# A change to a kernel

A Trainium2 kernel in Tile for eight cores. Each change is traced through the code before it is run; then its result is given, and at the end why.

## The inputs

From the reference program:

~~~python
D_MODEL = 2048
BATCH = 1
SEQ = 256
DEPTH = 1
CHUNK = 128
A_GROUPS = 8
A_WIDTH = 1024
A_GROUP_DIM = A_WIDTH // A_GROUPS
B_HEADS = 8
B_HEAD_DIM = 128
B_WIDTH = B_HEADS * B_HEAD_DIM
Q_BLOCK = 128
N_EXPERTS = 32
TOP_K = 4
D_EXPERT = 512
SWIGLU_LIMIT = 7.0
SWIGLU_ALPHA = 1.702
DEEPNORM_ALPHA = (2.0 * DEPTH) ** 0.25
DEEPNORM_BETA = (8.0 * DEPTH) ** -0.25
LN_EPS = 1e-5
NEG_INF = -1e30
IN_SPLITS = (A_WIDTH, 2 * A_WIDTH, 2 * A_WIDTH + B_WIDTH, 2 * A_WIDTH + 2 * B_WIDTH,
             2 * A_WIDTH + 3 * B_WIDTH, 2 * A_WIDTH + 3 * B_WIDTH + B_HEADS,
             2 * A_WIDTH + 3 * B_WIDTH + B_HEADS + D_MODEL)
IN_COLS = 2 * A_WIDTH + 3 * B_WIDTH + B_HEADS + 2 * D_MODEL
kernel_name = "hybrid_sgu_fox_moe_deepnorm_adaln"
_drawn_inputs = setup_float32
def setup_float32(seed: int = 0) -> dict:
    key = jax.random.key(0)
    ks = jax.random.split(key, 24)
    L, D, E, F = DEPTH, D_MODEL, N_EXPERTS, D_EXPERT
    def nrm(k, shape, scale):
        return jax.random.normal(k, shape, jnp.float32) * scale
    tril = jnp.tril(jnp.ones((CHUNK, CHUNK), jnp.float32))
    return {
        "x": nrm(ks[0], (BATCH, SEQ, D), 1.0),
        "c": nrm(ks[1], (BATCH, D), 1.0),
        "w_ada": nrm(ks[2], (L, D, 6 * D), 0.1 * D ** -0.5),
        "b_ada": nrm(ks[3], (L, 6 * D), 0.02),
        "w_in": nrm(ks[4], (L, D, IN_COLS), D ** -0.5),
        "b_f": 2.0 + nrm(ks[5], (L, B_HEADS), 0.5),
        "sgu_ln_g": 1.0 + nrm(ks[6], (L, A_GROUPS, A_GROUP_DIM), 0.02),
        "spatial_w": tril * nrm(ks[7], (L, A_GROUPS, CHUNK, CHUNK), CHUNK ** -0.5),
        "spatial_b": 1.0 + nrm(ks[8], (L, A_GROUPS, CHUNK), 0.02),
        "w_proj_a": nrm(ks[9], (L, A_WIDTH, D), A_WIDTH ** -0.5),
        "w_proj_b": nrm(ks[10], (L, B_WIDTH, D), B_WIDTH ** -0.5),
        "w_o": nrm(ks[11], (L, D, D), DEEPNORM_BETA * D ** -0.5),
        "ln1_g": 1.0 + nrm(ks[12], (L, D), 0.02),
        "ln1_b": nrm(ks[13], (L, D), 0.02),
        "router_w": nrm(ks[14], (L, D, E), D ** -0.5),
        "router_b": nrm(ks[15], (L, E), 0.01),
        "w_gate": nrm(ks[16], (L, E, D, F), D ** -0.5),
        "b_gate": nrm(ks[17], (L, E, F), 0.02),
        "w_up": nrm(ks[18], (L, E, D, F), D ** -0.5),
        "b_up": nrm(ks[19], (L, E, F), 0.02),
        "w_down": nrm(ks[20], (L, E, F, D), DEEPNORM_BETA * F ** -0.5),
        "b_down": nrm(ks[21], (L, E, D), 0.02),
        "ln2_g": 1.0 + nrm(ks[22], (L, D), 0.02),
        "ln2_b": nrm(ks[23], (L, D), 0.02),
    }
def setup_float32(seed=0):
    import zlib
    import numpy as np
    out = dict(_drawn_inputs(seed))
    spreads = {}
    factors = {'sgu_ln_g': 5.105,
     'spatial_b': 7.315,
     'router_b': 2.717,
     'b_gate': 8.0,
     'b_up': 8.0,
     'b_down': 6.401,
     'ln2_g': 2.831,
     'ln2_b': 2.879}
    for name, (base, spread) in spreads.items():
        noise = np.random.default_rng([zlib.crc32(name.encode()), seed]).standard_normal(out[name].shape)
        drawn = base * np.exp(spread * noise) if base else spread * noise
        out[name] = __import__('jax').numpy.asarray(drawn.astype(out[name].dtype))
    for name, factor in factors.items():
        out[name] = (out[name] * factor).astype(out[name].dtype)
    return out
def setup_inputs():
    return {k: jnp.asarray(v).astype(jnp.bfloat16) for k, v in setup_float32(0).items()}
~~~

## The kernel

This version passes the check below. Parts that the changes do not touch are left out, as marked.

~~~python
import contextlib
from concourse import mybir
import concourse.bass as bass
AX = ("core_a", "core_b", "hbm")
BF = mybir.dt.bfloat16
F32 = mybir.dt.float32
ALU = mybir.AluOpType
ACT = mybir.ActivationFunctionType
XAX = mybir.AxisListType.X
GROUPS = [list(range(8))]
ALPHA = 2.0 ** 0.25
EPS = 1e-5
C = 128
def input_shard_spec():
    return {
        "b_f": (None, AX),
        "sgu_ln_g": (None, AX, None),
        "spatial_w": (None, AX, None, None),
        "spatial_b": (None, AX, None),
        "w_proj_a": (None, None, AX),
        "w_proj_b": (None, None, AX),
        "w_o": (None, None, AX),
        "router_w": (None, AX, None),
        "w_gate": (None, AX, None, None),
        "b_gate": (None, AX, None),
        "w_up": (None, AX, None, None),
        "b_up": (None, AX, None),
        "w_down": (None, AX, None, None),
    }
def kernel(tc, ins, outs):
    nc = tc.nc
    V, A, G, T = nc.vector, nc.scalar, nc.gpsimd, nc.tensor
# ... lines 33 to 37 left out
    def load(dst, src, depth=None):
        depth = depth or depth_now[0]
        i = nc.sync.dma_start(out=dst, in_=src)
        if len(hist) >= depth:
            tc.add_manual_dep(
                i.ins, hist[-depth].ins.name,
                mybir.DependencyInfo(mybir.DependencyClass.Sync, mybir.DependencyReason.DATA),
                reason="keep the DMA queue shallow")
        hist.append(i)
        return i
    def small(dst, src):
        nc.sync.dma_start(out=dst, in_=src)
    with contextlib.ExitStack() as es:
        wp = es.enter_context(tc.sbuf_pool(name="wts", bufs=14))
        mp = es.enter_context(tc.sbuf_pool(name="mid", bufs=5))
        sp0 = es.enter_context(tc.sbuf_pool(name="one", bufs=1))
        pp = es.enter_context(tc.psum_pool(name="ps", bufs=8))
        es.enter_context(tc.manual_schedule(engines={mybir.EngineType.PE}))
        shared = {"t2": 4, "t1": 8, "o": 2, "keep": 1, "lnv": 1}
        tags = {}
        for n_ in ("th2", "g2n", "t1", "yT", "sq", "gg", "uu", "tg", "y2", "S", "SC"):
            tags[n_] = "t2"
        for n_ in ("vg", "uT", "yab", "ymix", "nlb", "pe0", "pe1", "mo", "yb", "yo", "fo", "P", "PT", "act", "o3", "snd"):
            tags[n_] = "t1"
        for n_ in ("condb", "gate", "o"):
            tags[n_] = "o"
        tags["axo"] = tags["x1a"] = "keep"
        tags["lnv"] = "lnv"
        class sp:
            @staticmethod
            def tile(shape, dt, name):
                tag = tags.get(name)
                if tag:
                    return sp0.tile(shape, dt, name=name, tag=tag, bufs=shared[tag])
                return sp0.tile(shape, dt, name=name)
        def bank(dt=F32):
            return pp.tile([128, 512 if dt == F32 else 1024], dt, name="bank", tag="bank")
        def wtile(shape, name):
            return wp.tile(shape, BF, name=name, tag="w")
        def mtile(shape, name):
            return mp.tile(shape, BF, name=name, tag="m")
        def ada_src(j):
            return ins["w_ada"][0, :, bass.ds(pid_sp * 256 + j * 2048, 256)].rearrange("(k p) f -> p k f", p=128)
        def win_src(col, n):
            return ins["w_in"][0, :, bass.ds(col, n)].rearrange("(k p) f -> p k f", p=128)
        def parts(dst, src, n=16, p=4):
            for i in range(p):
                load(dst[:, i * n // p:(i + 1) * n // p], src[:, i * n // p:(i + 1) * n // p])
        vecc = sp.tile([16, 128], BF, name="vecc")
        small(vecc[:], ins["c"][0, :].rearrange("(k p) -> k p", p=128))
        x = mtile([128, 2, 2048], "x")
        for tt in range(2):
            for h in range(2):
                load(x[:, tt, h * 1024:(h + 1) * 1024], ins["x"][0, tt * 128:(tt + 1) * 128, h * 1024:(h + 1) * 1024])
        bada = sp.tile([6, 256], BF, name="bada")
        small(bada[:], ins["b_ada"][0, :].rearrange("(j r) -> j r", j=6)[:, bass.ds(pid_sp * 256, 256)])
        ada = [None] * 6
        def load_ada(j):
            ada[j] = wtile([128, 16, 256], "ada%d" % j)
            parts(ada[j], ada_src(j))
        load_ada(0)
        load_ada(1)
        wg = []
        def load_g(ab):
            wg.append(wtile([128, 16, 256], "wg%d" % ab))
            parts(wg[ab], win_src(pid_sp * 256 + (5128, 7176)[ab], 256))
        load_g(0)
        wvf = wtile([128, 16, 129], "wvf")
        load(wvf[:, :, 128:129], win_src(pid_sp + 5120, 1))
        parts(wvf[:, :, 0:128], win_src(pid_sp * 128 + 4096, 128), p=2)
        bft = sp.tile([128, 1], BF, name="bft")
        small(bft[:], ins["b_f"][0, :].partition_broadcast(128))
        wkq = wtile([128, 2, 16, 128], "wkq")
        parts(wkq[:, 0], win_src(pid_sp * 128 + 3072, 128), p=2)
        parts(wkq[:, 1], win_src(pid_sp * 128 + 2048, 128), p=2)
        wau = wtile([128, 2, 16, 128], "wau")
        parts(wau[:, 0], win_src(pid_sp * 128 + 1024, 128), p=2)
        sw = sp.tile([128, 128], BF, name="sw")
        small(sw[:], ins["spatial_w"][0, 0])
        sb = sp.tile([128, 128], BF, name="sb")
        small(sb[:], ins["spatial_b"][0, 0].partition_broadcast(128))
        parts(wau[:, 1], win_src(pid_sp * 128, 128), p=2)
        vecs = sp.tile([65, 128], BF, name="vecs")
        small(vecs[0:16, :], ins["ln1_g"][0, :].rearrange("(k p) -> k p", p=128))
        small(vecs[16:32, :], ins["ln1_b"][0, :].rearrange("(k p) -> k p", p=128))
        small(vecs[32:48, :], ins["b_gate"][0].rearrange("e (f p) -> (e f) p", p=128))
        small(vecs[48:64, :], ins["b_up"][0].rearrange("e (f p) -> (e f) p", p=128))
        small(vecs[64:65, :], ins["sgu_ln_g"][0])
        load_g(1)
        wpr = wtile([128, 2, 8, 256], "wpr")
        parts(wpr[:, 1], ins["w_proj_b"][0].rearrange("(k p) f -> p k f", p=128), 8, 2)
        parts(wpr[:, 0], ins["w_proj_a"][0].rearrange("(k p) f -> p k f", p=128), 8, 2)
        rw = sp.tile([128, 2, 32], BF, name="rw")
        small(rw[:], ins["router_w"][0].rearrange("(m p) e -> p m e", p=128))
        rb = sp.tile([128, 32], BF, name="rb")
        small(rb[:], ins["router_b"][0].partition_broadcast(128))
        wo = wtile([128, 16, 256], "wo")
        parts(wo, ins["w_o"][0].rearrange("(k p) f -> p k f", p=128))
        for j in (2, 4, 3, 5):
            load_ada(j)
        bd = sp.tile([128, 512], BF, name="bd")
        for n in range(4):
            small(bd[32 * n:32 * n + 32, :], ins["b_down"][0, :, n * 512:(n + 1) * 512])
        def load_lnv(which):
            t = sp.tile([128, 2, 512], BF, name="lnv")
            for i, nm in enumerate((which + "_g", which + "_b")):
                small(t[:, i, :], ins[nm][0, :].rearrange("(c f) -> c f", c=4).unsqueeze(1).to_broadcast([4, 32, 512]))
            return t
        xT = mtile([128, 16, 256], "xT")
# ... lines 147 to 149 left out
        modf = sp.tile([128, 8, 2, 2], F32, name="modf")
        ABf = sp.tile([128, 8, 4], F32, name="ABf")
        abf = sp.tile([128, 8, 64], F32, name="abf")
        g2c = sp.tile([128, 8, 2], F32, name="g2c")
        lpf = sp.tile([128, 8, 70], F32, name="lpf")
        ident2 = sp.tile([128, 2, 256], BF, name="ident2")
        V.memset(ident2[:], 0.0)
        for tt in range(2):
            G.affine_select(out=ident2[:, tt, :], in_=ident2[:, tt, :], pattern=[[-1, 256]],
                            compare_op=ALU.not_equal, fill=1.0, base=tt * 128, channel_multiplier=1)
        ident = ident2[:, 0, 0:128]
        onesf = sp.tile([128, 128], F32, name="onesf")
        V.memset(onesf[:], 1.0)
        onesb = sp.tile([128, 128], BF, name="onesb")
# ... lines 164 to 168 left out
        U = sp.tile([128, 128], F32, name="U")
        G.affine_select(out=U[:], in_=onesf[:], pattern=[[1, 128]], compare_op=ALU.is_ge, fill=0.0,
                        base=0, channel_multiplier=-1)
        Ub = sp.tile([128, 128], BF, name="Ub")
        G.affine_select(out=Ub[:], in_=onesb[:], pattern=[[1, 128]], compare_op=ALU.is_ge, fill=0.0,
                        base=0, channel_multiplier=-1)
        Us = sp.tile([128, 128], BF, name="Us")
        G.affine_select(out=Us[:], in_=onesb[:], pattern=[[1, 128]], compare_op=ALU.is_gt, fill=0.0,
                        base=0, channel_multiplier=-1)
        Mneg = sp.tile([128, 128], BF, name="Mneg")
# ... lines 179 to 181 left out
        iof = sp.tile([128, C], F32, name="iof")
        G.iota(iof[:], pattern=[[1, C]], base=1, channel_multiplier=0, allow_small_or_imprecise_dtypes=True)
        epsr = sp.tile([1, 3], F32, name="epsr")
        V.memset(epsr[:], 0.0)
        V.memset(epsr[:, 1:2], EPS)
        nhalf = sp.tile([128, 2], F32, name="nhalf")
        V.memset(nhalf[:], -0.5)
        def rsqrt(dst, v, n):
            V.tensor_scalar(dst, v, EPS, None, ALU.add)
            G.tensor_tensor(dst, dst, nhalf[:, 0:n], ALU.pow)
        pv = bank(BF)
        T.transpose(pv[:, 0:16], vecc[:], ident[0:16, 0:16])
        cT_ = sp.tile([128, 16], F32, name="cT_")
        V.tensor_copy(cT_[:], pv[:, 0:16])
        th = sp.tile([128, 16], F32, name="th")
        A.activation(th[:], cT_[:], ACT.Tanh, scale=0.5)
        c2 = sp.tile([128, 16], F32, name="c2")
        V.tensor_scalar(c2[:], cT_[:], 0.5, None, ALU.mult)
        cond = sp.tile([128, 16], BF, name="cond")
# ... lines 201 to 212 left out
        bTt = sp.tile([128, 12], F32, name="bTt")
        V.tensor_copy(bTt[:], pvb[:, 0:12])
        bT = bTt[:].rearrange("p (m j) -> p j m", m=2)
        def mod_cols(pm, c, j):
            for m in range(2):
                for k in range(16):
                    T.matmul(pm[:, 2 * c + m:2 * c + m + 1], lhsT=ada[j][:, k, m * 128:(m + 1) * 128],
                             rhs=cond[:, k:k + 1], start=(k == 0), stop=(k == 15))
# ... lines 221 to 223 left out
        mod = sp.tile([128, 2, 2], F32, name="mod")
# ... lines 225 to 230 left out
        def warm(ap, n):
            pw_ = bank()
            for i in range(n):
                T.matmul(pw_[:, 0:256], lhsT=ident, rhs=ap, start=(i == 0), stop=(i == n - 1))
# ... lines 235 to 242 left out
        axo = sp.tile([128, 2, 256], F32, name="axo")
        vg = sp.tile([128, 2, 128], F32, name="vg")
        vb = sp.tile([128, 2, 128], BF, name="vb")
        fx = sp.tile([128, 2], F32, name="fx")
        def ztok(w, n):
            pz = bank()
            for tt in range(2):
                for k in range(16):
                    T.matmul(pz[:, tt * n:(tt + 1) * n], lhsT=hT[:, k, tt * 128:(tt + 1) * 128], rhs=w[:, k, :],
                             start=(k == 0), stop=(k == 15))
            return pz[:, 0:2 * n].rearrange("p (a f) -> p a f", a=2)
        def zT(w, cols, pz=None, off=0):
            pz = pz or bank()
            for i in range(off, off + cols // 128):
                for k in range(16):
                    T.matmul(pz[:, i * 256:(i + 1) * 256], lhsT=w[:, k, i * 128:(i + 1) * 128], rhs=hT[:, k, :],
                             start=(k == 0), stop=(k == 15))
            return pz
        qT = sp.tile([128, 256], BF, name="qT")
        kT = sp.tile([128, 256], BF, name="kT")
        uT = sp.tile([128, 256], F32, name="uT")
# ... lines 264 to 267 left out
        nab = sp.tile([128, 2], F32, name="nab")
        V.scalar_tensor_tensor(nab[:], fx[:], -1.0, fx[:], ALU.mult, ALU.min)
        en = sp.tile([128, 2], F32, name="en")
        A.activation(en[:], nab[:], ACT.Exp)
        ln = sp.tile([128, 2], F32, name="ln")
        A.activation(ln[:], en[:], ACT.Ln, bias=1.0)
        mn = sp.tile([128, 2], F32, name="mn")
        V.tensor_scalar(mn[:], fx[:], 0.0, None, ALU.min)
        nlf = sp.tile([128, 2], F32, name="nlf")
        V.tensor_tensor(nlf[:], ln[:], mn[:], ALU.subtract)
        nlb = sp.tile([128, 2, 128], F32, name="nlb")
        for tt in range(2):
# ... lines 280 to 294 left out
        P = sp.tile([128, 3, 128], BF, name="P")
        for qb, (pb, n) in enumerate(((ps, 128), (ps1, 256))):
            nmx = sp.tile([128, 1], F32, name="nmx%d" % qb)
            V.tensor_reduce(nmx[:], pb[:, 0:n], XAX, ALU.max, negate=True)
            pe = sp.tile([128, 256], F32, name="pe%d" % qb)
            sm = sp.tile([128, 1], F32, name="sm%d" % qb)
            A.activation(pe[:, 0:n], pb[:, 0:n], ACT.Exp, bias=nmx[:], accum_out=sm[:])
            ri = sp.tile([128, 1], F32, name="ri%d" % qb)
            V.reciprocal(ri[:], sm[:])
            V.tensor_scalar(P[:, qb:2 * qb + 1, :].rearrange("p a t -> p (a t)"), pe[:, 0:n], ri[:], None, ALU.mult)
        gate = sp.tile([128, 2, 2, 256], F32, name="gate")
        def gates(ab, pz):
            th2 = sp.tile([128, 512], F32, name="th2")
            A.activation(th2[:], pz[:], ACT.Tanh, scale=0.5)
            V.tensor_scalar(gate[:, ab].rearrange("p m t -> p (m t)"), th2[:], 0.5, 0.5, ALU.mult, ALU.add)
# ... lines 310 to 313 left out
        vT = sp.tile([128, 65], F32, name="vT")
        V.tensor_copy(vT[:], pv[:, 0:65])
        yab = sp.tile([128, 2, 256], BF, name="yab")
        vn = sp.tile([128, 2, 128], BF, name="vn")
        for tt in range(2):
            st = sp.tile([128, 6], F32, name="st%d" % tt)
            V.bn_stats(st[:], vg[:, tt, :])
            mv = sp.tile([128, 2], F32, name="mv%d" % tt)
            V.bn_aggr(mv[:], st[:])
            rs = sp.tile([128, 1], F32, name="rs%d" % tt)
# ... lines 324 to 327 left out
        wT = sp.tile([128, 128], BF, name="wT")
# ... lines 329 to 332 left out
        PT = sp.tile([128, 3, 128], BF, name="PT")
# ... lines 334 to 345 left out
        for tt in range(2):
            T.matmul(pmix[:, tt * 128:(tt + 1) * 128], lhsT=vn[:, tt, :], rhs=wT[:], start=True, stop=True)
        ymix = sp.tile([128, 2, 128], F32, name="ymix")
        for tt in range(2):
# ... lines 350 to 356 left out
        mo = sp.tile([128, 2, 256], BF, name="mo")
        pps = [bank() for m in range(2)]
        def proj(ab, m):
            for g in range(8):
                T.matmul(pps[m][:, ab * 256:(ab + 1) * 256], lhsT=wpr[:, ab, g, m * 128:(m + 1) * 128],
                         rhs=yabf[:, ab, g, :], start=(g == 0), stop=(g == 7))
        proj(1, 0)
        proj(1, 1)
        for m in range(2):
            proj(0, m)
            t1 = sp.tile([128, 2, 256], F32, name="t1")
# ... lines 368 to 371 left out
        yT = sp.tile([128, 2, 256], F32, name="yT")
        lp = sp.tile([128, 2, 35], F32, name="lp")
        yb = sp.tile([128, 2, 256], BF, name="yb")
        yo = sp.tile([128, 2, 2, 128], BF, name="yo")
        pmo = [bank() for m in range(2)]
        pm2 = bank()
        lno = sp.tile([128, 2, 2], F32, name="lno")
        V.tensor_copy(lno[:], vT[:, 0:32].rearrange("p (a k) -> p a k", a=2)[:, :, bass.ds(pid_v * 2, 2)])
        def mix(m, mk):
            for r in range(8):
                T.matmul(pmo[m][:, 0:256], lhsT=wo[:, 2 * r + mk, m * 128:(m + 1) * 128], rhs=mg[:, mk, r, :],
                         start=(mk == 0 and r == 0), stop=(mk == 1 and r == 7))
        def evac(m):
            V.scalar_tensor_tensor(yT[:, m, :], pmo[m][:, 0:256], g1[:, m:m + 1], axo[:, m, :], ALU.mult, ALU.add)
            V.tensor_copy(yb[:, m, :], yT[:, m, :])
        def send_y(m):
            pyt = bank(BF)
            for tt in range(2):
                T.transpose(pyt[:, tt * 128:(tt + 1) * 128], yb[:, m, tt * 128:(tt + 1) * 128], ident)
            V.tensor_copy(yo[:, m].rearrange("p a t -> p (a t)"), pyt[:, 0:256])
            for tt in range(2):
                sq = sp.tile([128, 128], BF, name="sq%d%d" % (m, tt))
                A.activation(sq[:], pyt[:, tt * 128:(tt + 1) * 128], ACT.Square, accum_out=lp[:, tt, 33 + m:34 + m])
            sem = (s4b, s4c)[m]
            i = cc.remote_dma_broadcast_einops(yf[:, m].rearrange("p r a j -> p r (a j)"), yo[:, m].rearrange("p a t -> p (a t)"),
                                               remote_sem=sem, repeat="R p f -> S p R f")
            cc.wait_inc(sem, i, acquire=[yf[:, m]])
# ... lines 399 to 403 left out
        g1 = sp.tile([128, 2], F32, name="g1")
# ... lines 405 to 409 left out
        sc2 = sp.tile([128, 2], F32, name="sc2")
        V.scalar_tensor_tensor(sc2[:], pm2[:, 4:6], 1.0, bT[:, 4, :], ALU.add, ALU.add)
        AB = sp.tile([128, 2, 2], F32, name="AB")
        V.tensor_tensor(AB[:], lno[:], sc2[:].unsqueeze(1).to_broadcast([128, 2, 2]), ALU.mult)
        abrw = sp.tile([128, 2, 2, 32], F32, name="abrw")
        arw = sp.tile([128, 2, 33], F32, name="arw")
# ... lines 416 to 420 left out
        for tt in range(2):
# ... lines 422 to 425 left out
        i1 = cc.remote_dma_broadcast_einops(lpf[:], lp[:].rearrange("p a f -> p (a f)"), remote_sem=s4a, repeat="R p f -> S p R f")
        cc.wait_inc(s4a, i1, acquire=[lpf[:]])
        mod_cols(pm2, 1, 3)
        V.tensor_tensor(AB[:, 1, :], AB[:, 1, :], pm2[:, 2:4], ALU.add)
# ... lines 430 to 436 left out
        abp = sp.tile([128, 64], F32, name="abp")
# ... lines 438 to 440 left out
        inc += cc.remote_dma_broadcast_einops(ABf[:], AB[:].rearrange("p a m -> p (a m)"),
                                              remote_sem=s1b, repeat="R p f -> S p R f")
        cc.wait_inc(s1b, inc, acquire=[ABf[:], abf[:]])
        first.close()
        wgt, wut, wdt = {}, {}, {}
        for e in range(4):
            depth_now[0] = 4 if e == 0 else 6
            for nm, d in (("w_gate", wgt), ("w_up", wut)):
                src = ins[nm][0, e].rearrange("(k p) f -> p k f", p=128)
                d[e] = []
                for h in range(2):
                    t = wtile([128, 8, 512], "%s%d%d" % (nm, e, h))
                    parts(t, src[:, 8 * h:8 * h + 8], 8)
                    d[e].append(t)
            src = ins["w_down"][0, e].rearrange("(k p) f -> p k f", p=128)
            wdt[e] = []
            for h in range(2):
                t = wtile([128, 2, 4, 512], "w_down%d%d" % (e, h))
                for j in range(2):
                    n = 2 * h + j
                    if (e, n) == (3, 3):
                        for c0 in (0, 256):
                            load(t[:, j, :, c0:c0 + 256], src[:, :, n * 512 + c0:n * 512 + c0 + 256])
                    else:
                        parts(t[:, j], src[:, :, n * 512:(n + 1) * 512], 4, 2)
                wdt[e].append(t)
        lnv1 = load_lnv("ln1")
        tot = sp.tile([128, 2, 35], F32, name="tot")
        V.tensor_reduce(tot[:].rearrange("p a f -> p (a f)"), lpf[:].rearrange("p r f -> p f r"), XAX, ALU.add)
        mu = sp.tile([128, 2], F32, name="mu")
        V.tensor_scalar(mu[:], tot[:, :, 32], 1.0 / 2048, None, ALU.mult)
        nmu = sp.tile([128, 2], F32, name="nmu")
        V.tensor_scalar(nmu[:], tot[:, :, 32], -1.0 / 2048, None, ALU.mult)
        m2 = sp.tile([128, 2], F32, name="m2")
        V.tensor_tensor(m2[:], mu[:], mu[:], ALU.mult)
        var = sp.tile([128, 2], F32, name="var")
        V.scalar_tensor_tensor(var[:], tot[:, :, 33], 1.0 / 2048, m2[:], ALU.mult, ALU.subtract)
        V.scalar_tensor_tensor(var[:], tot[:, :, 34], 1.0 / 2048, var[:], ALU.mult, ALU.add)
        rstd = sp.tile([128, 2], F32, name="rstd")
        rsqrt(rstd[:], var[:], 2)
        yn = mtile([128, 2, 2048], "yn")
        nmr = sp.tile([128, 1], F32, name="nmr")
        V.tensor_tensor(nmr[:], nmu[:, 1:2], rstd[:, 1:2], ALU.mult)
        def ynv(tt):
            return yn[:, tt, :].rearrange("p (r m j) -> p m r j", r=8, m=2), yf[:, :, :, tt, :]
        V.tensor_scalar(*ynv(0), mu[:, 0:1], rstd[:, 0:1], ALU.subtract, ALU.mult)
        for m in range(2):
            A.activation(ynv(1)[0][:, m], ynv(1)[1][:, m], ACT.Identity, bias=nmr[:], scale=rstd[:, 1:2])
        abs_ = sp.tile([128, 64], F32, name="abs")
        V.tensor_reduce(abs_[:], abf[:].rearrange("p r f -> p f r"), XAX, ALU.add)
        V.tensor_tensor(abs_[:, 32:64], abs_[:, 32:64], rb[:], ALU.add)
        lg = sp.tile([128, 2, 36], F32, name="lg")
        V.memset(lg[:], 3e38)
        t8 = sp.tile([128, 2, 8], F32, name="t8")
        rep = sp.tile([128, 2, 36], F32, name="rep")
        nm8 = sp.tile([128, 2], F32, name="nm8")
        ex = sp.tile([128, 2, 32], F32, name="ex")
        msk = sp.tile([128, 2, 32], F32, name="msk")
        sme = sp.tile([128, 2], F32, name="sme")
        cmb = sp.tile([128, 2, 32], F32, name="cmb")
        lt = sp.tile([128, 2, 32], F32, name="lt")
        for tt in range(2):
            V.scalar_tensor_tensor(lt[:, tt, :], abs_[:, 0:32], nmu[:, tt:tt + 1], tot[:, tt, 0:32], ALU.mult, ALU.add)
            V.scalar_tensor_tensor(lg[:, tt, 0:32], lt[:, tt, :], rstd[:, tt:tt + 1], abs_[:, 32:64], ALU.mult, ALU.add)
            V.max(t8[:, tt, :], lg[:, tt, 0:32])
        V.tensor_scalar(nm8[:], t8[:, :, 0], -1.0, None, ALU.mult)
        V.memset(t8[:, :, 4:8], 3e38)
        for tt in range(2):
            V.match_replace(rep[:, tt, :], t8[:, tt, :], lg[:, tt, :], -3e38)
            A.activation(ex[:, tt, :], lg[:, tt, 0:32], ACT.Exp, bias=nm8[:, tt:tt + 1])
        V.tensor_tensor(msk[:], rep[:, :, 0:32], lg[:, :, 0:32], ALU.not_equal)
        mlb = sp.tile([128, 2, 4], BF, name="mlb")
        V.tensor_copy(mlb[:], msk[:, :, bass.ds(pid_v * 4, 4)])
        ppos = bank()
        T.matmul(ppos[:, 0:4], lhsT=Us[:], rhs=mlb[:, 0, :], start=True, stop=True)
        T.matmul(ppos[:, 4:8], lhsT=onesb[:], rhs=mlb[:, 0, :], start=True, stop=False)
        T.matmul(ppos[:, 4:8], lhsT=Us[:], rhs=mlb[:, 1, :], start=False, stop=True)
        pos = sp.tile([128, 2, 4], F32, name="pos")
        V.scalar_tensor_tensor(pos[:], ppos[:, 0:8].rearrange("p (a e) -> p a e", a=2), 1.0, mlb[:], ALU.add, ALU.mult)
        S = sp.tile([128, 8, C], BF, name="S")
        for tt in range(2):
            V.tensor_tensor(S[:, 4 * tt:4 * tt + 4, :], iof[:].unsqueeze(1).to_broadcast([128, 4, C]),
                            pos[:, tt, :].unsqueeze(2).to_broadcast([128, 4, C]), ALU.is_equal)
        for tt in range(2):
            V.scalar_tensor_tensor(cmb[:, tt, :], ex[:, tt, :], 1.0, msk[:, tt, :], ALU.mult, ALU.mult,
                                   accum_out=sme[:, tt:tt + 1])
        rse = sp.tile([128, 2], F32, name="rse")
        V.reciprocal(rse[:], sme[:])
        cl = sp.tile([128, 2, 4], F32, name="cl")
        V.tensor_copy(cl[:], cmb[:, :, bass.ds(pid_v * 4, 4)])
        for tt in range(2):
            V.tensor_scalar(cl[:, tt, :], cl[:, tt, :], rse[:, tt:tt + 1], None, ALU.mult)
        xg = [mtile([128, 8, 4 * C], "xg%d" % h) for h in range(2)]
        for k in range(16):
            pg = bank()
            for tt in range(2):
                T.matmul(pg[:], lhsT=yn[:, tt, k * 128:(k + 1) * 128],
                         rhs=S[:, tt * 4:tt * 4 + 4, :].rearrange("p e s -> p (e s)"), start=(tt == 0), stop=(tt == 1))
            a_ap, b_ap = ABf[:, k // 2, k % 2:k % 2 + 1], ABf[:, k // 2, 2 + k % 2:3 + k % 2]
            dst = xg[k // 8][:, k % 8, :]
            if k % 2 == 0:
                A.activation(dst, pg[:], ACT.Identity, bias=b_ap, scale=a_ap)
            else:
                V.tensor_scalar(dst, pg[:], a_ap, b_ap, ALU.mult, ALU.add)
        bgu = vT[:, 32:64].rearrange("p (w e f) -> p w e f", w=2, e=4)
        bu1 = sp.tile([128, 4, 4], F32, name="bu1")
        V.tensor_scalar(bu1[:], bgu[:, 1], 1.0, None, ALU.add)
        def gate_half(e):
            gg = sp.tile([128, 4, C], F32, name="gg")
            tg = sp.tile([128, 4, C], F32, name="tg")
            for ft in range(4):
                pgu = bank()
                for k in range(16):
                    T.matmul(pgu[:, 0:C], lhsT=wgt[e][k // 8][:, k % 8, ft * 128:(ft + 1) * 128],
                             rhs=xg[k // 8][:, k % 8, e * C:(e + 1) * C], start=(k == 0), stop=(k == 15))
                V.tensor_scalar(gg[:, ft, :], pgu[:, 0:C], bgu[:, 0, e, ft:ft + 1], 7.0, ALU.add, ALU.min)
            for h in range(2):
                g_, t_ = (t[:, 2 * h:2 * h + 2, :].rearrange("p f s -> p (f s)") for t in (gg, tg))
                A.activation(t_, g_, ACT.Tanh, scale=0.851)
                V.scalar_tensor_tensor(t_, t_, 1.0, g_, ALU.add, ALU.mult)
            return tg
        def up_half(e, tg):
            uu = sp.tile([128, 4, C], F32, name="uu")
            act = sp.tile([128, 4, C], BF, name="act")
            for ft in range(4):
                pgu = bank()
                for k in range(16):
                    T.matmul(pgu[:, 0:C], lhsT=wut[e][k // 8][:, k % 8, ft * 128:(ft + 1) * 128],
                             rhs=xg[k // 8][:, k % 8, e * C:(e + 1) * C], start=(k == 0), stop=(k == 15))
                V.tensor_scalar(uu[:, ft, :], pgu[:, 0:C], bu1[:, e, ft:ft + 1], 8.0, ALU.add, ALU.min)
                V.scalar_tensor_tensor(act[:, ft, :], uu[:, ft, :], -6.0, tg[:, ft, :], ALU.max, ALU.mult)
            return act
        def down(act, wd, n):
            pd = bank()
            for ft in range(4):
                T.matmul(pd[:], lhsT=act[:, ft, :], rhs=wd[n // 2][:, n % 2, ft, :], start=(ft == 0), stop=(ft == 3))
            return pd
        def combine(e, o_ap, n, t2):
            pc = bank()
            b_ap = base[:, t2, n * 512:(n + 1) * 512]
            T.matmul(pc[:], lhsT=WT[:, e, t2, :], rhs=o_ap, start=True, stop=True)
            if e == 0:
                (V.tensor_copy if t2 else A.copy)(b_ap, pc[:])
            else:
                V.tensor_tensor(b_ap, pc[:], b_ap, ALU.add)
        rv = mtile([128, 4096], "rv")
        fin = mtile([128, 2, 8, 256], "fin")
        base = mtile([128, 2, 2048], "base")
        cc = es.enter_context(tc.collective(replica_groups=GROUPS, shared_outs=[rv[:], fin[:], g2c[:]], sems=8))
        mod_cols(pm2, 3, 5)
        g2o = sp.tile([128, 2], F32, name="g2o")
        V.scalar_tensor_tensor(g2o[:], pm2[:, 6:8], 1.0, bT[:, 5, :], ALU.add, ALU.add)
        inc = cc.remote_dma_broadcast_einops(g2c[:], g2o[:], remote_sem=cc.sems[7], repeat="R p f -> S p R f")
        cc.wait_inc(cc.sems[7], inc, acquire=[g2c[:]])
        g2d = sp0.tile([128, 16, 128], BF, name="g2d", tag="o", bufs=shared["o"])
        G.tensor_tensor(g2d[:], ident.unsqueeze(1).to_broadcast([128, 16, 128]),
                        g2c[:].rearrange("p r m -> p (r m)").unsqueeze(2).to_broadcast([128, 16, 128]), ALU.mult)
        act = up_half(0, gate_half(0))
        tg1 = gate_half(1)
        SC = sp.tile([128, 8, C], BF, name="SC")
        clh = sp.tile([128, 8], F32, name="clh")
        V.tensor_scalar(clh[:], cl[:].rearrange("p a e -> p (a e)"), 0.5, None, ALU.mult)
        V.tensor_tensor(SC[:], S[:], clh[:].unsqueeze(2).to_broadcast([128, 8, C]), ALU.mult)
        pwt = bank(BF)
        for e in range(4):
            for tt in range(2):
                T.transpose(pwt[:, e * 256 + tt * 128:e * 256 + (tt + 1) * 128], SC[:, tt * 4 + e, :], ident)
        WT = sp.tile([128, 4, 2, 128], BF, name="WT")
        for t2 in range(2):
            V.tensor_copy(WT[:, :, t2, :].rearrange("p e (s a) -> p e s a", a=16),
                          pwt[:].rearrange("p (e s t a) -> p t e s a", e=4, t=2, a=16)[:, t2])
        sel = sp.tile([128, 2, 32], BF, name="sel")
        V.tensor_copy(sel[:], ident2[:, :, bass.ds(pid_v * 32, 32)])
        px1 = bank()
        for c4 in range(4):
            for tt in range(2):
                T.matmul(px1[32 * c4:32 * c4 + 32, :], lhsT=sel[:, tt, :], rhs=yn[:, tt, c4 * 512:(c4 + 1) * 512],
                         start=(tt == 0), stop=(tt == 1), tile_position=(0, 32 * c4))
        cn = sp.tile([128, 2, 4, 32], BF, name="cn")
        for tt in range(2):
            V.tensor_scalar(cn[:, tt], cmb[:, tt, :].unsqueeze(1).to_broadcast([128, 4, 32]), rse[:, tt:tt + 1], None, ALU.mult)
        pcn = bank()
        for tt in range(2):
            T.matmul(pcn[:, 0:32], lhsT=cn[:, tt].rearrange("p n e -> p (n e)"), rhs=sel[:, tt, :], start=(tt == 0), stop=(tt == 1))
        cown = sp.tile([128, 32], BF, name="cown")
        V.tensor_copy(cown[:], pcn[:, 0:32])
        pgn = bank()
        for n in range(4):
            T.matmul(pgn[32 * n:32 * n + 32, :], lhsT=onesb[:, 0:32], rhs=g2d[:, 4 * n:4 * n + 4, :].rearrange("p a f -> p (a f)"),
                     start=True, stop=True, tile_position=(0, 32 * n))
        pbd = bank()
        for n in range(4):
            rows = slice(32 * n, 32 * n + 32)
            T.matmul(pbd[rows, :], lhsT=cown[rows, :], rhs=bd[rows, :], start=True, stop=True, tile_position=(32 * n, 32 * n))
        x1a = sp.tile([128, 512], F32, name="x1a")
        V.tensor_tensor(x1a[:], px1[:], lnv1[:, 0, :], ALU.mult)
        V.tensor_tensor(x1a[:], x1a[:], lnv1[:, 1, :], ALU.add)
        g2n = sp.tile([128, 512], F32, name="g2n")
        A.copy(g2n[:], pgn[:])
        V.tensor_tensor(g2n[:], pbd[:], g2n[:], ALU.mult)
        V.scalar_tensor_tensor(x1a[:], x1a[:], ALPHA, g2n[:], ALU.mult, ALU.add)
        lnv2 = load_lnv("ln2")
        g32 = sp.tile([128, 32], F32, name="g32")
        V.tensor_reduce(g32[:], ident.rearrange("p (c j) -> p j c", c=4), XAX, ALU.add)
        G4 = sp.tile([128, 128], F32, name="G4")
        V.tensor_scalar(G4[:].rearrange("p (c j) -> p c j", c=4), g32[:].unsqueeze(1).to_broadcast([128, 4, 32]),
                        0.25, None, ALU.mult)
        g2v = sp.tile([128, 2048], BF, name="g2v")
        for n in range(4):
            pg2 = bank()
            T.matmul(pg2[:], lhsT=onesb[:], rhs=g2d[:, 4 * n:4 * n + 4, :].rearrange("p a f -> p (a f)"), start=True, stop=True)
            A.copy(g2v[:, n * 512:(n + 1) * 512], pg2[:])
        prev = None
        for e in range(4):
            if e > 0:
                tg = tg1 if e == 1 else gate_half(e)
                for n in range(4):
                    for t2 in range(2):
                        combine(e - 1, prev[:, n * 512:(n + 1) * 512], n, t2)
                act = up_half(e, tg)
            if e < 3:
                prev = sp.tile([128, 2048], BF, name="o")
                for n in range(4):
                    pd = down(act, wdt[e], n)
                    V.tensor_tensor(prev[:, n * 512:(n + 1) * 512], pd[:], g2v[:, n * 512:(n + 1) * 512], ALU.mult)
        ra = sp.tile([128, 16], F32, name="ra")
        V.tensor_reduce(ra[:], ident.rearrange("p (r a) -> p a r", r=8), XAX, ALU.add)
        rsel = sp.tile([128, 2, 32], BF, name="rsel")
        V.memset(rsel[:], 0.0)
        for t2 in range(2):
            V.tensor_copy(rsel[:, t2, 16 * t2:16 * t2 + 16], ra[:])
        chunks = ((0, 512), (512, 512), (1024, 512), (1536, 256), (1792, 256))
        o3s = {}
        def last_down(c):
            c0, w = chunks[c]
            pd = bank()
            for ft in range(4):
                T.matmul(pd[:, 0:w], lhsT=act[:, ft, :], rhs=wdt[3][c0 // 1024][:, c0 // 512 % 2, ft, c0 % 512:c0 % 512 + w],
                         start=(ft == 0), stop=(ft == 3))
            o3s[c] = sp.tile([128, 512], BF, name="o3")
            V.tensor_tensor(o3s[c][:, 0:w], pd[:, 0:w], g2v[:, c0:c0 + w], ALU.mult)
        def last_combine(c):
            c0, w = chunks[c]
            snd = sp0.tile([128, 2, w], BF, name="snd", tag="t2", bufs=shared["t2"])
            for t2 in range(2):
                pc = bank()
                if t2 == 0:
                    T.matmul(pc[:, 0:w], lhsT=ident, rhs=base[:, t2, c0:c0 + w], start=True, stop=False)
                T.matmul(pc[:, 0:w], lhsT=WT[:, 3, t2, :], rhs=o3s[c][:, 0:w], start=(t2 == 1), stop=True)
                if t2 == 0:
                    A.copy(snd[:, t2, :], pc[:, 0:w])
                else:
                    V.tensor_tensor(snd[:, t2, :], pc[:, 0:w], base[:, t2, c0:c0 + w], ALU.add)
            dst = rv[:, 2 * c0:2 * c0 + 2 * w].rearrange("p (t f) -> p t f", t=2)
            inc = cc.remote_dma_broadcast_einops(dst, snd[:], remote_sem=cc.sems[c],
                                                 rearrange="R (S a) T f -> S (R a) T f", sizes={"a": 16})
            cc.wait_inc(cc.sems[c], inc, acquire=[dst])
        def last_sum(c):
            c0, w = chunks[c]
            n = c0 // 512
            for f0 in range(0, w, 256):
                dst = (pf, pf2)[(c0 + f0) // 256 % 2]
                for t2 in range(2):
                    r0 = 2 * c0 + t2 * w + f0
                    T.matmul(dst[32 * n:32 * n + 32, 0:256], lhsT=rsel[:, t2, :], rhs=rv[:, r0:r0 + 256],
                             start=(t2 == 0), stop=(t2 == 1), tile_position=(0, 32 * n))
        pf = bank()
        pf2 = bank()
# ... lines 709 to 718 left out
        pst = bank()
        T.matmul(pst[:, 0:3], lhsT=onesf[0:1, :], rhs=epsr[:], start=True, stop=False)
        for c in range(5):
            last_sum(c)
        y2 = sp.tile([128, 512], F32, name="y2")
        st2 = sp.tile([128, 2, 6], F32, name="st2")
        for h in range(2):
            cs = slice(256 * h, 256 * h + 256)
            V.tensor_tensor(y2[:, cs], (pf, pf2)[h][:, 0:256], x1a[:, cs], ALU.add)
            V.bn_stats(st2[:, h, :], y2[:, cs])
        mv2 = sp.tile([128, 3], F32, name="mv2")
        V.bn_aggr(mv2[:, 0:2], st2[:])
        V.scalar_tensor_tensor(mv2[:, 1:2], mv2[:, 0:1], mv2[:, 0:1], mv2[:, 1:2], ALU.mult, ALU.add)
        V.tensor_scalar(mv2[:, 2:3], mv2[:, 0:1], -1.0, None, ALU.mult)
        T.matmul(pst[:, 0:3], lhsT=G4[:], rhs=mv2[:], start=False, stop=True)
        ms = sp.tile([128, 3], F32, name="ms")
        V.tensor_copy(ms[:], pst[:, 0:3])
        v2 = sp.tile([128, 1], F32, name="v2")
        V.scalar_tensor_tensor(v2[:], ms[:, 0:1], ms[:, 2:3], ms[:, 1:2], ALU.mult, ALU.add)
        r2 = sp.tile([128, 1], F32, name="r2")
        G.tensor_tensor(r2[:], v2[:], nhalf[:, 0:1], ALU.pow)
        fo = sp.tile([128, 2, 256], BF, name="fo")
        for h in range(2):
            cs = slice(256 * h, 256 * h + 256)
            V.scalar_tensor_tensor(y2[:, cs], y2[:, cs], ms[:, 0:1], lnv2[:, 0, cs], ALU.subtract, ALU.mult)
        for h in range(2):
            V.scalar_tensor_tensor(fo[:, h], y2[:, h * 256:(h + 1) * 256], r2[:], lnv2[:, 1, h * 256:(h + 1) * 256],
                                   ALU.mult, ALU.add)
            inc = cc.remote_dma_broadcast_einops(fin[:, h], fo[:, h], remote_sem=cc.sems[5 + h], repeat="R p f -> S p R f")
            cc.wait_inc(cc.sems[5 + h], inc, acquire=[fin[:, h]])
            for c4 in range(4):
                c0 = c4 * 512 + h * 256
                (nc.sync if c4 % 2 else nc.scalar).dma_start(
                    out=out[0, :, c0:c0 + 256].rearrange("(r t) f -> t r f", r=8),
                    in_=fin[32 * c4:32 * c4 + 32, h])
~~~

## The check

Each version is built for the chip and then run in the instruction-level simulator with its race detector on. The run must end, and the outputs must be finite and agree with the reference within bounds. A version can fail by a data race, a semaphore race, a deadlock, NaN or inf, wrong values, a read of memory that it has not written, or a refusal by the build. The simulator fills memory that was never written with NaN and refuses most reads of bytes that still belong to an earlier tile. Tile gives a tile its slot at its first write; tiles of one tag take their slots in the order in which the code first writes them, while other ready work may be reordered; a deadlock over slots is found when the kernel is built.

## Change 1, to the kernel above

~~~diff
--- before.py
+++ after.py
@@ -10,7 +10,7 @@
 GROUPS = [list(range(8))]
 ALPHA = 2.0 ** 0.25
 EPS = 1e-5
-C = 128
+C = 112
 def input_shard_spec():
     return {
         "b_f": (None, AX),
@@ -48,18 +48,18 @@
     def small(dst, src):
         nc.sync.dma_start(out=dst, in_=src)
     with contextlib.ExitStack() as es:
-        wp = es.enter_context(tc.sbuf_pool(name="wts", bufs=14))
-        mp = es.enter_context(tc.sbuf_pool(name="mid", bufs=5))
+        wp = es.enter_context(tc.sbuf_pool(name="wts", bufs=13))
+        mp = es.enter_context(tc.sbuf_pool(name="mid", bufs=6))
         sp0 = es.enter_context(tc.sbuf_pool(name="one", bufs=1))
         pp = es.enter_context(tc.psum_pool(name="ps", bufs=8))
         es.enter_context(tc.manual_schedule(engines={mybir.EngineType.PE}))
         shared = {"t2": 4, "t1": 8, "o": 2, "keep": 1, "lnv": 1}
         tags = {}
-        for n_ in ("th2", "g2n", "t1", "yT", "sq", "gg", "uu", "tg", "y2", "S", "SC"):
+        for n_ in ("og", "actv", "th2", "g2n", "t1", "yT", "sq", "gg", "uu", "tg", "y2", "S", "SC"):
             tags[n_] = "t2"
-        for n_ in ("vg", "uT", "yab", "ymix", "nlb", "pe0", "pe1", "mo", "yb", "yo", "fo", "P", "PT", "act", "o3", "snd"):
+        for n_ in ("perm", "tgo", "vg", "uT", "yab", "ymix", "nlb", "pe0", "pe1", "mo", "yb", "yo", "fo", "P", "PT", "act", "o3", "snd"):
             tags[n_] = "t1"
-        for n_ in ("condb", "gate", "o"):
+        for n_ in ("lpf", "gate", "o"):
             tags[n_] = "o"
         tags["axo"] = tags["x1a"] = "keep"
         tags["lnv"] = "lnv"
@@ -534,14 +534,14 @@
         for k in range(16):
             pg = bank()
             for tt in range(2):
-                T.matmul(pg[:], lhsT=yn[:, tt, k * 128:(k + 1) * 128],
+                T.matmul(pg[:, 0:4 * C], lhsT=yn[:, tt, k * 128:(k + 1) * 128],
                          rhs=S[:, tt * 4:tt * 4 + 4, :].rearrange("p e s -> p (e s)"), start=(tt == 0), stop=(tt == 1))
             a_ap, b_ap = ABf[:, k // 2, k % 2:k % 2 + 1], ABf[:, k // 2, 2 + k % 2:3 + k % 2]
             dst = xg[k // 8][:, k % 8, :]
             if k % 2 == 0:
-                A.activation(dst, pg[:], ACT.Identity, bias=b_ap, scale=a_ap)
+                A.activation(dst, pg[:, 0:4 * C], ACT.Identity, bias=b_ap, scale=a_ap)
             else:
-                V.tensor_scalar(dst, pg[:], a_ap, b_ap, ALU.mult, ALU.add)
+                V.tensor_scalar(dst, pg[:, 0:4 * C], a_ap, b_ap, ALU.mult, ALU.add)
         bgu = vT[:, 32:64].rearrange("p (w e f) -> p w e f", w=2, e=4)
         bu1 = sp.tile([128, 4, 4], F32, name="bu1")
         V.tensor_scalar(bu1[:], bgu[:, 1], 1.0, None, ALU.add)
@@ -573,12 +573,12 @@
         def down(act, wd, n):
             pd = bank()
             for ft in range(4):
-                T.matmul(pd[:], lhsT=act[:, ft, :], rhs=wd[n // 2][:, n % 2, ft, :], start=(ft == 0), stop=(ft == 3))
+                T.matmul(pd[0:C], lhsT=act[:, ft, :], rhs=wd[n // 2][:, n % 2, ft, :], start=(ft == 0), stop=(ft == 3))
             return pd
         def combine(e, o_ap, n, t2):
             pc = bank()
             b_ap = base[:, t2, n * 512:(n + 1) * 512]
-            T.matmul(pc[:], lhsT=WT[:, e, t2, :], rhs=o_ap, start=True, stop=True)
+            T.matmul(pc[:], lhsT=WT[0:C, e, t2, :], rhs=o_ap, start=True, stop=True)
             if e == 0:
                 (V.tensor_copy if t2 else A.copy)(b_ap, pc[:])
             else:
@@ -597,6 +597,14 @@
                         g2c[:].rearrange("p r m -> p (r m)").unsqueeze(2).to_broadcast([128, 16, 128]), ALU.mult)
         act = up_half(0, gate_half(0))
         tg1 = gate_half(1)
+        mxp = sp.tile([128, 1], BF, name="mxp")
+        V.tensor_reduce(mxp[:], pos[:].rearrange("p a e -> p (a e)"), XAX, ALU.max)
+        pmx = bank(BF)
+        T.transpose(pmx[0:1, 0:128], mxp[:], ident)
+        mxi = sp.tile([1, 1], mybir.dt.int32, name="mxi")
+        V.tensor_reduce(mxi[:], pmx[0:1, 0:128], XAX, ALU.max)
+        clo = sp.tile([128, 2, 4], BF, name="clo")
+        V.scalar_tensor_tensor(clo[:], pos[:], C + 0.5, cl[:], ALU.is_gt, ALU.mult)
         SC = sp.tile([128, 8, C], BF, name="SC")
         clh = sp.tile([128, 8], F32, name="clh")
         V.tensor_scalar(clh[:], cl[:].rearrange("p a e -> p (a e)"), 0.5, None, ALU.mult)
@@ -604,11 +612,11 @@
         pwt = bank(BF)
         for e in range(4):
             for tt in range(2):
-                T.transpose(pwt[:, e * 256 + tt * 128:e * 256 + (tt + 1) * 128], SC[:, tt * 4 + e, :], ident)
+                T.transpose(pwt[0:C, e * 256 + tt * 128:e * 256 + (tt + 1) * 128], SC[:, tt * 4 + e, :], ident)
         WT = sp.tile([128, 4, 2, 128], BF, name="WT")
         for t2 in range(2):
-            V.tensor_copy(WT[:, :, t2, :].rearrange("p e (s a) -> p e s a", a=16),
-                          pwt[:].rearrange("p (e s t a) -> p t e s a", e=4, t=2, a=16)[:, t2])
+            V.tensor_copy(WT[0:C, :, t2, :].rearrange("p e (s a) -> p e s a", a=16),
+                          pwt[0:C].rearrange("p (e s t a) -> p t e s a", e=4, t=2, a=16)[:, t2])
         sel = sp.tile([128, 2, 32], BF, name="sel")
         V.tensor_copy(sel[:], ident2[:, :, bass.ds(pid_v * 32, 32)])
         px1 = bank()
@@ -650,19 +658,76 @@
             pg2 = bank()
             T.matmul(pg2[:], lhsT=onesb[:], rhs=g2d[:, 4 * n:4 * n + 4, :].rearrange("p a f -> p (a f)"), start=True, stop=True)
             A.copy(g2v[:, n * 512:(n + 1) * 512], pg2[:])
+        def overflow():
+            hall = wtile([128, 16, 256], "hall")
+            for k in range(16):
+                ph = bank(BF)
+                for tt in range(2):
+                    T.transpose(ph[:, tt * 128:(tt + 1) * 128], yn[:, tt, k * 128:(k + 1) * 128], ident)
+                V.tensor_scalar(hall[:, k, :].rearrange("p (t s a) -> p t s a", t=2, a=16),
+                                ph[:, 0:256].rearrange("p (s t a) -> p t s a", t=2, a=16),
+                                ABf[:, k // 2, k % 2:k % 2 + 1], ABf[:, k // 2, 2 + k % 2:3 + k % 2], ALU.mult, ALU.add)
+            pcl = bank()
+            idp = ident2[:].rearrange("p u (s t a) -> p u t s a", t=2, a=16)
+            perm = sp.tile([128, 2, 2, 128], BF, name="perm")
+            V.tensor_copy(perm[:].rearrange("p u t (s a) -> p u t s a", a=16), idp)
+            for t2 in range(2):
+                for tt in range(2):
+                    T.matmul(pcl[:, 4 * t2:4 * t2 + 4], lhsT=perm[:, tt, t2, :], rhs=clo[:, tt, :], start=(tt == 0), stop=(tt == 1))
+            wts = sp.tile([128, 2, 4], F32, name="wts")
+            V.tensor_scalar(wts[:].rearrange("p t e -> p (t e)"), pcl[:, 0:8], 0.5, None, ALU.mult)
+            ws = [wtile([128, 8, 512], "ovw%d" % i) for i in range(6)]
+            for e in range(4):
+                for i, nm in enumerate(("w_gate", "w_up")):
+                    src = ins[nm][0, e].rearrange("(k p) f -> p k f", p=128)
+                    for h in range(2):
+                        A.dma_start(out=ws[2 * i + h][:], in_=src[:, 8 * h:8 * h + 8])
+                src = ins["w_down"][0, e].rearrange("(k p) f -> p k f", p=128)
+                for h in range(2):
+                    for j in range(2):
+                        A.dma_start(out=ws[4 + h][:, 4 * j:4 * j + 4], in_=src[:, :, (2 * h + j) * 512:(2 * h + j + 1) * 512])
+                actv = sp.tile([128, 4, 256], BF, name="actv")
+                for ft in range(4):
+                    pgu = bank()
+                    for i in range(2):
+                        for k in range(16):
+                            T.matmul(pgu[:, i * 256:(i + 1) * 256], lhsT=ws[2 * i + k // 8][:, k % 8, ft * 128:(ft + 1) * 128],
+                                     rhs=hall[:, k, :], start=(k == 0), stop=(k == 15))
+                    gg = sp.tile([128, 4, 128], F32, name="gg")
+                    gu = gg[:].rearrange("p (i f) s -> p i (f s)", i=2)
+                    V.tensor_scalar(gu[:, 0], pgu[:, 0:256], bgu[:, 0, e, ft:ft + 1], 7.0, ALU.add, ALU.min)
+                    V.tensor_scalar(gu[:, 1], pgu[:, 256:512], bu1[:, e, ft:ft + 1], 8.0, ALU.add, ALU.min)
+                    tgo = sp.tile([128, 256], F32, name="tgo")
+                    A.activation(tgo[:], gu[:, 0], ACT.Tanh, scale=0.851)
+                    V.scalar_tensor_tensor(tgo[:], tgo[:], 1.0, gu[:, 0], ALU.add, ALU.mult)
+                    V.scalar_tensor_tensor(actv[:, ft, :], gu[:, 1], -6.0, tgo[:], ALU.max, ALU.mult)
+                for n in range(4):
+                    cols = slice(n * 512, (n + 1) * 512)
+                    for t2 in range(2):
+                        pd = bank()
+                        for ft in range(4):
+                            T.matmul(pd[:], lhsT=actv[:, ft, t2 * 128:(t2 + 1) * 128],
+                                     rhs=ws[4 + n // 2][:, 4 * (n % 2) + ft, :], start=(ft == 0), stop=(ft == 3))
+                        og = sp.tile([128, 512], F32, name="og")
+                        V.scalar_tensor_tensor(og[:], pd[:], wts[:, t2, e:e + 1], g2v[:, cols], ALU.mult, ALU.mult)
+                        V.tensor_tensor(base[:, t2, cols], og[:], base[:, t2, cols], ALU.add)
+        load_max = nc.values_load(mxi[0:1, 0:1], min_val=0, max_val=256)
         prev = None
         for e in range(4):
             if e > 0:
+                if e == 3:
+                    with tc.If(load_max > C):
+                        overflow()
                 tg = tg1 if e == 1 else gate_half(e)
                 for n in range(4):
                     for t2 in range(2):
-                        combine(e - 1, prev[:, n * 512:(n + 1) * 512], n, t2)
+                        combine(e - 1, prev[0:C, n * 512:(n + 1) * 512], n, t2)
                 act = up_half(e, tg)
             if e < 3:
                 prev = sp.tile([128, 2048], BF, name="o")
                 for n in range(4):
                     pd = down(act, wdt[e], n)
-                    V.tensor_tensor(prev[:, n * 512:(n + 1) * 512], pd[:], g2v[:, n * 512:(n + 1) * 512], ALU.mult)
+                    V.tensor_tensor(prev[0:C, n * 512:(n + 1) * 512], pd[0:C], g2v[0:C, n * 512:(n + 1) * 512], ALU.mult)
         ra = sp.tile([128, 16], F32, name="ra")
         V.tensor_reduce(ra[:], ident.rearrange("p (r a) -> p a r", r=8), XAX, ALU.add)
         rsel = sp.tile([128, 2, 32], BF, name="rsel")
@@ -675,10 +740,10 @@
             c0, w = chunks[c]
             pd = bank()
             for ft in range(4):
-                T.matmul(pd[:, 0:w], lhsT=act[:, ft, :], rhs=wdt[3][c0 // 1024][:, c0 // 512 % 2, ft, c0 % 512:c0 % 512 + w],
+                T.matmul(pd[0:C, 0:w], lhsT=act[:, ft, :], rhs=wdt[3][c0 // 1024][:, c0 // 512 % 2, ft, c0 % 512:c0 % 512 + w],
                          start=(ft == 0), stop=(ft == 3))
             o3s[c] = sp.tile([128, 512], BF, name="o3")
-            V.tensor_tensor(o3s[c][:, 0:w], pd[:, 0:w], g2v[:, c0:c0 + w], ALU.mult)
+            V.tensor_tensor(o3s[c][0:C, 0:w], pd[0:C, 0:w], g2v[0:C, c0:c0 + w], ALU.mult)
         def last_combine(c):
             c0, w = chunks[c]
             snd = sp0.tile([128, 2, w], BF, name="snd", tag="t2", bufs=shared["t2"])
@@ -686,7 +751,7 @@
                 pc = bank()
                 if t2 == 0:
                     T.matmul(pc[:, 0:w], lhsT=ident, rhs=base[:, t2, c0:c0 + w], start=True, stop=False)
-                T.matmul(pc[:, 0:w], lhsT=WT[:, 3, t2, :], rhs=o3s[c][:, 0:w], start=(t2 == 1), stop=True)
+                T.matmul(pc[:, 0:w], lhsT=WT[0:C, 3, t2, :], rhs=o3s[c][0:C, 0:w], start=(t2 == 1), stop=True)
                 if t2 == 0:
                     A.copy(snd[:, t2, :], pc[:, 0:w])
                 else:
~~~

### Trace

1. The hunks, in order.
   - `C = 112`: shapes of `iof`, `S`, `SC`, `xg`, `gg`, `tg`, `uu` and `act`.
   - Pools: `wts` 14 to 13, `mid` 5 to 6. Tags: `og`, `actv` join `t2`; `perm`, `tgo` join `t1`; `lpf` replaces `condb` in `o`.
   - Gather: `pg[:, 0:4 * C]`.
   - `down`/`combine`: partitions `0:C`.
   - New `mxp`, `pmx`, `mxi`, `clo`; transposes and `WT` cut to `0:C`.
   - New `overflow()`, `values_load`, `tc.If(load_max > C)` at e == 3; `prev` cut to `0:C`.
   - `last_down`/`last_combine` cut to `0:C`.

2. `C = 112`. `S` is [128,8,112], so four experts give 448 columns. `pg[:, 0:448]` is 1792 bytes, within one 2 KiB bank. `xg` is 8·448·2 = 7168 bytes in an 8192-byte slot. `gate_half` reads `xg[...][:, k % 8, e*C:(e+1)*C]`; for e = 3 that is 336:448, all written. `gg[:, 2h:2h+2, :]` flattens to 224 contiguous columns. This closes.

3. Are partitions 112..127 read anywhere? `pd[0:C]` is written with lhsT `act[:, ft, :]` of 112 columns, and `prev[0:C]` is formed from `pd[0:C]` and `g2v[0:C]`. `combine` contracts `WT[0:C]` against `prev[0:C]`. `pwt[0:C]` is written by transposing a [128,112] input, and `WT[0:C]` copies exactly that. `o3s[c][0:C]`, `pd[0:C]` and `WT[0:C, 3]` match too. An output of 112 partitions also sets the quadrant's written-bits on the four inactive rows, as the Trainium skill's PSUM page says, but nothing accumulates or reads there: each group opens with `start`. Closed by `rhs=o3s[c][0:C, 0:w]`.

4. The `w` pool. Early tiles in load order: ada0, ada1, wg0, wvf, wkq, wau, wg1, wpr, wo, ada2, ada4, ada3, ada5, indices 0 to 12. Thus 13 slots fill before the experts. Expert 0's first tile (13) needs a release such as ada0's, an early matmul operand. ada5 stays until `mod_cols(pm2, 3, 5)`; the other 12 slots take experts 0 and 1 (13 to 24), so `gate_half(0)` and `up_half(0)` can run. Index 25 can take ada5's slot, and `mod_cols(pm2, 3, 5)` precedes `up_half(0)` on PE. The last expert tile, 36, needs about tile 23, expert 1's first down tile, freed by `down` at e = 1. No cycle there.

5. `overflow` takes `hall` plus six `ws`: 7 tiles, indices 37 to 43. At e == 3 the code has run `down(act, wdt[2], n)`, so experts 0 to 2 are finished. Expert 3's six tiles are live, unread until `gate_half(3)` after the block. 6 + 7 = 13, an exact fit. Is `hall` first written before expert 3's tiles? No, their loads stand far earlier in the code. Closed by `bufs=13`.

6. The `mid` pool. `yn` is now read in `overflow` by `T.transpose(ph..., yn...)`. Live there: `yn`, `xg0`, `xg1`, `rv`, `fin`, `base`, six. `base` is first written by `combine(0)` while `yn` is held: with six slots it has one. Space: one 8192-byte slot less in `wts`, one more in `mid`, net zero.

7. Tag `o`: two slots, of 4096 bytes. `lpf` is 8·70·4 = 2240, and `gate` is 4096. Then come `g2d` and three `prev` tiles. `lpf`'s only printed reader is `tot`'s reduce; that waits through `acquire=[lpf[:]]`. `g2d` is written after `tot` and the gate use, so a slot is free. The first `prev` takes the other. The second needs `g2d`, last read by the `pg2` matmuls ahead of the loop, and the third needs prev0, last read by `combine(0)` before. Could a peer write `lpf` late, into `g2d`? All sends into it are counted by `s4a` before `tot`. The opening of the first collective is left out, and so is any use of `condb`; nothing printed uses that name, so its removal has no visible effect.

8. Tags `t2` and `t1` inside `overflow`. `actv` is 4·256·2 = 2048 bytes, `gg` there 4·128·4 = 2048, `og` 2048; the slot is already 2048 from `th2`. First writes run gg(ft 0), actv, gg(ft 1) and so on, then og eight times. Live at once: actv, one or two gg, or actv and og, under four. Is an outer `t2` tile held across the block? `tg` of e = 2 was consumed by `up_half(2)`, and tg1 at e = 1; `SC` by the transposes; `g2n` by `x1a`. `perm` is 1024 bytes and `tgo` 1024, the size of `vg`. `act` of e = 2 is finished by `down`. No slot cycle.

9. `mxp` reduces `pos` with max into bf16. Is precision lost? `pos` lies in 0..256, and bf16 holds integers to 256 exactly. Max does not accumulate, so a low-precision accumulation check has no sum to object to. `T.transpose(pmx[0:1, 0:128], mxp[:], ident)` takes [128,1] to [1,128], 128 even contiguous slots, all written. `V.tensor_reduce(mxi[:], ...)` reads PSUM on VectorE, legal, and writes int32 in SBUF, small and exact. `values_load` has bounds 0..256, which hold. Closed.

10. `clo` = (`pos` > 112.5)·`cl`. `iof` runs 1..112, so a token with `pos` 113 or more has a zero row in `S`; the two paths partition tokens. `load_max > C` holds exactly when some `clo` may be non-zero. `cl` and `pos` are written before. b_down enters through `cown` from all of `cmb`, without capacity, so nothing is lost or doubled.

11. Layout in `overflow`. `WT` puts token (s,t,a) at t2 = t, column (s a). `hall` stores `p t s a` from `p (s t a)`, the same order. `perm[p,u,t,(s a)]` is 1 where column (s,t,a) of `ident2` names token u·128+p, so `pcl` holds `clo` of that token. The copy into `perm` has four free dimensions (2,2,8,16); the Trainium skill's SBUF page names a 4-D tensor layout of step pairs, and it fits. The factor 0.5 matches `clh`, and `tgo` matches `gate_half`.

12. PSUM groups there. `pcl` opens columns 0:4, closes them, then opens 4:8; `start` clears bits, not data. `pgu` likewise finishes columns 0:256 before 256:512. `pd` is a single use; `ph` takes two transposes, into columns 0:128 and 128:256. `og` multiplies one PSUM operand by SBUF `g2v`, so there is only one PSUM tensor input. `base` is complete for experts 0 and 1 by then, and `combine(2)` adds afterwards.

13. `ws` is reloaded each e. Is the rewrite ordered behind the previous e's matmuls? Same tiles, so Tile places the wait (WAR). The loads are plain copies issued from ScalarE on HWDGE, 128 partitions outermost, shapes [128,8,512] and [128,4,512] matching their sources. Far fewer than 65,535 descriptors per engine.

14. Cores may differ in `load_max`. Is there any remote send or `wait_inc` in the block? None: the chunk sends come after it, so a core that skips the block cannot miss a count. An SBUF tile last read in the block (`yn`) needs no successor: no `mid` tile follows `base`.

15. Weighing. No certain fault was found. The riskiest new access is the read of `yn` and seven extra `w` slots inside `tc.If`; the slot sums 6 + 7 = 13 and six `mid` tiles close it. What remains open is builder behaviour around the conditional and the left-out lines on `condb` and `lpf`. The forecast is a pass.

Verdict before the run: it passes the check (chance of passing: 72 in 100).

### Result

The version passed the check.

## Why change 1 passed

A near version deadlocked:

~~~text
concourse.bass_interp.DeadlockException: Deadlock detected!
Tile gg_2158 (needed by I-2035, BassTileConditionalBlock from kernel.py::724) is waiting for a slot of tag 't2' of pool 'one' (bufs=4); only 1 of that tag's slots is held (by tg_1934), but this control-flow block can't start until as many are free as its body uses.
If the tiles on a line above must be live at the same time, raise bufs= for their tag or give some of them another tag.
Core 0, ins I-3051, InstMatmult from kernel.py::569 deadlocked waiting for instruction I-3041, InstMatmult from kernel.py::710 to start in instruction I-3051
[cut]
~~~

From that version to this one:

~~~diff
--- before.py
+++ after.py
@@ -8,5 +8,4 @@
 ACT = mybir.ActivationFunctionType
 XAX = mybir.AxisListType.X
-ENG = (mybir.EngineType.PE, mybir.EngineType.Activation, mybir.EngineType.DVE)
 GROUPS = [list(range(8))]
 ALPHA = 2.0 ** 0.25
@@ -713,15 +712,15 @@
                         V.scalar_tensor_tensor(og[:], pd[:], wts[:, t2, e:e + 1], g2v[:, cols], ALU.mult, ALU.mult)
                         V.tensor_tensor(base[:, t2, cols], og[:], base[:, t2, cols], ALU.add)
-        load_max = nc.values_load(mxi[0:1, 0:1], engines=ENG, min_val=0, max_val=256)
+        load_max = nc.values_load(mxi[0:1, 0:1], min_val=0, max_val=256)
         prev = None
         for e in range(4):
             if e > 0:
+                if e == 3:
+                    with tc.If(load_max > C):
+                        overflow()
                 tg = tg1 if e == 1 else gate_half(e)
                 for n in range(4):
                     for t2 in range(2):
                         combine(e - 1, prev[0:C, n * 512:(n + 1) * 512], n, t2)
-                if e == 3:
-                    with tc.If(load_max > C):
-                        overflow()
                 act = up_half(e, tg)
             if e < 3:
~~~

The place that could most easily break is the `t2` tag, with four slots. The message states the rule: a control-flow block cannot start until as many slots are free as its body uses. `overflow()` first-writes `gg`, `actv` and `og` tiles in `t2`, so every outer `t2` tile still needed after the block blocks it.

In the near version `with tc.If(load_max > C)` stands after `tg = tg1 if e == 1 else gate_half(e)` and before `act = up_half(e, tg)`. The tile `tg` is written before the block and read after it by `V.scalar_tensor_tensor(act[:, ft, :], uu[:, ft, :], -6.0, tg[:, ft, :], ALU.max, ALU.mult)`. It keeps its slot; the message names one holder, tg_1934, and the `tg` of `gate_half(3)` is the only tile of that name written before the block and read after it. The block waits for that slot, and `up_half`, which would free it, comes after the block.

The passing version puts the `If` ahead of `gate_half(e)` at e == 3. The previous `tg` was last read by `up_half(2)`; `S`, `SC` and `g2n` have their last readers earlier, and `snd` comes later. All four slots can come free. The diff also drops `engines=ENG`; the message does not point to that.

On a chip. No chip run of this version is shown, and a pass in the simulator leaves that open.

The trace in hindsight. The forecast was right. Step 8 decided it: it asked whether an outer `t2` tile is held across the block and closed that with `tg` consumed by `up_half(2)`. Its measure, "under four" live at once, is not the rule; the message shows the block needs its body's slots free before it starts, and one held slot was enough to deadlock.

Step 5's "6 + 7 = 13, an exact fit" recounts correctly and meets that stricter rule for tag `w`.

Step 3 miscounts: an output on 112 partitions leaves rows 112 to 127 of its last quadrant inactive, which is sixteen rows, not four. Its conclusion stands, since nothing reads or accumulates on those rows. No other false step was found. Step 7 left the users of `condb` and the early part of `lpf` to left-out lines; the pass settles that doubt, and the one about the builder's handling of the conditional, for the build and simulator only. Whether the block's body was executed in this run is not shown.

To carry over. When a conditional block whose body takes pool tiles is added or moved, list for each tag whose tiles its body first-writes the outer tiles written before it and read only after it: where the body first-writes at least as many tiles of the tag as the tag has slots, as with `t2` here, one such tile is enough to keep the block from starting.
